# A change to a kernel

A Trainium2 kernel in Tile. Each change is traced through the code before it is run; then its result is given, and at the end why.

## The inputs

From the reference program:

~~~python
D_MODEL = 1024
BATCH = 1
SEQ = 1024
DEPTH = 1
DEC_BATCH = 8
DEC_SEQ = 4
PAST_LEN = 4096
PAGE_SIZE = 128
N_HEADS = 8
KV_HEADS = 2
GROUP = N_HEADS // KV_HEADS
HEAD_DIM = 64
Q_W = N_HEADS * HEAD_DIM
KV_W = KV_HEADS * HEAD_DIM
WINDOW = 128
REL_BUCKETS = 32
REL_MAX_DIST = 128
D_RNN = D_MODEL
RNN_BLOCKS = 16
RNN_BS = D_RNN // RNN_BLOCKS
CONV_W = 4
RG_C = 8.0
D_FF = 4 * D_MODEL
PLE_DIM = 256
EPS = 1e-6
NEG_INF = -1e30
IN_SIZES = (Q_W, KV_W, KV_W, D_RNN, D_RNN, D_MODEL, D_MODEL)
IN_COLS = sum(IN_SIZES)
IN_SPLITS = [int(s) for s in np.cumsum(IN_SIZES)[:-1]]
kernel_name = "hybrid_swa_sink_rglru_decode_step"
~~~

The reference program's inputs, by name, type and shape:

~~~text
x_prompt: float32 [1, 1024, 1024]
x_sample: float32 [8, 4, 1024]
cache_k_win: float32 [1, 8, 128, 2, 64]
cache_v_win: float32 [1, 8, 128, 2, 64]
state_conv: float32 [1, 8, 3, 1024]
state_h: float32 [1, 8, 1024]
p_prompt: float32 [1, 1, 1024, 256]
p_sample: float32 [1, 8, 4, 256]
rel_bias: float32 [32, 8]
norm1_g: float32 [1, 1024]
w_in: float32 [1, 1024, 4864]
q_norm_g: float32 [1, 64]
k_norm_g: float32 [1, 64]
sinks: float32 [1, 8]
w_o_attn: float32 [1, 512, 1024]
conv_w: float32 [1, 4, 1024]
conv_b: float32 [1, 1024]
rg_wa: float32 [1, 16, 64, 64]
rg_ba: float32 [1, 1024]
rg_wx: float32 [1, 16, 64, 64]
rg_bx: float32 [1, 1024]
rg_lambda: float32 [1, 1024]
w_o_rnn: float32 [1, 1024, 1024]
w_out: float32 [1, 1024, 1024]
norm2_g: float32 [1, 1024]
w_up: float32 [1, 1024, 4096]
w_down: float32 [1, 4096, 1024]
ple_norm_g: float32 [1, 1024]
w_ple_gate: float32 [1, 1024, 1024]
w_ple: float32 [1, 256, 1024]
~~~

## The kernel

This version passes the check below. Parts that the changes do not touch are left out, as marked.

~~~python
import heapq
import math
from collections import deque
from contextlib import ExitStack
import numpy as np
import concourse.bass as bass
import concourse.tile as tile
from concourse import mybir
from concourse._compat import with_exitstack
F32 = mybir.dt.float32
F32R = mybir.dt.float32r
AF = mybir.ActivationFunctionType
ALU = mybir.AluOpType
P = 128
D = 1024
KT = D // P
NP = 1024
NB, NT = 8, 4
NS = NB * NT
T = NP + NS
CW = T // 3
CH = [(c * CW, CW) for c in range(3)]
H, G, HD, WIN = 8, 2, 64, 128
QW, KVW = 512, 128
FF = 4096
PLE = 256
EPS = 1e-6
NEG = -1e30
UL = 384
OFF_K, OFF_V = QW, QW + KVW
OFF_XR = QW + 2 * KVW
OFF_GR, OFF_GA, OFF_GRL = OFF_XR + D, OFF_XR + 2 * D, OFF_XR + 3 * D
# ... lines 33 to 45 left out
def sample_mask():
    return np.where(np.arange(P)[:, None] // 16 == np.arange(NS)[None, :] // NT, 0.0, NEG).astype(np.float32)
class Flow:
    def __init__(self):
        self.now, self.count, self.queue = 0, 0, []
    def later(self, chunks, fn):
        heapq.heappush(self.queue, (self.now + chunks, self.count, fn))
        self.count += 1
    def run(self, steps, chunks=0):
        def resume():
            wait = next(steps, None)
            if wait is not None:
                self.later(wait, resume)
        self.later(chunks, resume)
    def step(self):
        self.now += 1
        while self.queue and self.queue[0][0] <= self.now:
            heapq.heappop(self.queue)[2]()
    def finish(self):
        while self.queue:
            self.step()
@with_exitstack
def trunk(ctx: ExitStack, tc: tile.TileContext, I, O):
    nc = tc.nc
    PE, ACT, DVE, POOL, SP = nc.tensor, nc.scalar, nc.vector, nc.gpsimd, nc.sync
    def f32(ap):
        return ap.bitcast(F32)
    ctx.enter_context(tc.manual_schedule())
    flow = Flow()
    pool = lambda name, bufs=1, **kw: ctx.enter_context(tc.tile_pool(name=name, bufs=bufs, **kw))
# ... lines 76 to 78 left out
    big = pool("big")
    early = tc.tile_pool(name="early", bufs=1)
# ... lines 81 to 84 left out
    def main_bank():
        return pm.tile([P, 512], F32, tag="m", name="m")
    def bank():
        return po.tile([P, 512], F32, tag="o", name="o")
    def chunk_tmp(tag, dt=F32, bufs=2):
        return late.tile([P, CW], dt, tag=tag, name=tag, bufs=bufs)
    coming, raws, ready = deque(), deque(), deque()
    def fetch():
        if coming:
            load, split = coming.popleft()
            raws.append((load(), split))
    def divide():
        if raws:
            raw, split = raws.popleft()
            ready.append(split(raw))
            fetch()
    def weights():
        divide()
        return ready.popleft()
    def split_w(raw, nk, low=DVE):
        hi = wpool.tile([P, KT, P], F32R, tag="wh", name="wh")
        lo = wpool.tile([P, KT, P], F32R, tag="wl", name="wl")
        ACT.copy(hi[:, :nk, :], raw[:, :nk, :])
        low.tensor_tensor(lo[:, :nk, :], raw[:, :nk, :], f32(hi[:, :nk, :]), op=ALU.subtract)
        return hi, lo
    def raw_tile():
        return wpool.tile([P, KT, P], F32, tag="wraw", name="wraw")
    def use_w(w, c0, nk=KT, r0=0, low=DVE):
        def load():
            raw = raw_tile()
            SP.dma_start(raw[:, :nk, :], w[r0:r0 + nk * P, c0:c0 + P].rearrange("(k p) c -> p k c", p=P))
            return raw
        coming.append((load, lambda raw: split_w(raw, nk, low)))
    def use_w_q(w, j):
        def load():
            raw = raw_tile()
            for g in range(G):
                c0 = (4 * g + j) * HD
                SP.dma_start(raw[:, :, g * HD:(g + 1) * HD], w[:, c0:c0 + HD].rearrange("(k p) c -> p k c", p=P))
            return raw
        coming.append((load, lambda raw: split_w(raw, KT)))
    def use_w_att(w, c0):
        def load():
            raw = raw_tile()
            for g in range(G):
                SP.dma_start(raw[g * HD:(g + 1) * HD, :4, :],
                             w[g * 256:(g + 1) * 256, c0:c0 + P].rearrange("(k p) c -> p k c", p=HD))
            return raw
        coming.append((load, lambda raw: split_w(raw, 4)))
    def use_w_rg(j):
        def load():
            raw = raw_tile()
            wr = raw[:, :2, :]
            POOL.memset(wr, 0.0)
            for i, name in enumerate(("rg_wa", "rg_wx")):
                for b in range(2):
                    o = slice(b * HD, (b + 1) * HD)
                    SP.dma_start(wr[o, i, o], I[name][0, 2 * j + b])
            return wr
        def split(wr):
            rg = big.tile([P, 4, P], F32R, tag="d5", name="rg")
            ACT.copy(rg[:, 0:2, :], wr)
            DVE.tensor_tensor(rg[:, 2:4, :], wr, f32(rg[:, 0:2, :]), op=ALU.subtract)
            return rg[:, 0:2, :], rg[:, 2:4, :]
        coming.append((load, split))
    def use_w_ple(j):
        def load():
            raw = raw_tile()[:, :2, :]
            SP.dma_start(raw, I["w_ple"][0, :, j * P:(j + 1) * P].rearrange("(k p) c -> p k c", p=P))
            return raw
        def split(raw):
            w = big.tile([P, 4, P], F32R, tag=("e7", "e0")[j % 2], name="wple")
            ACT.copy(w[:, 0:2, :], raw)
            DVE.tensor_tensor(w[:, 2:4, :], raw, f32(w[:, 0:2, :]), op=ALU.subtract)
            return w[:, 0:2, :], w[:, 2:4, :]
        coming.append((load, split))
    w_in = I["w_in"][0]
    GA_ORDER = (5, 0, 6, 4, 1, 2, 3, 7)
    use_w(w_in, OFF_K, low=POOL)
    use_w(w_in, OFF_V)
    for j in range(4):
# ... lines 166 to 184 left out
    for j in range(KT):
        gate, ple = lambda j=j: use_w(I["w_ple_gate"][0], j * P), lambda j=j: use_w_ple(j)
        for use in (gate, ple) if j < KT - 1 else (ple, gate):
            use()
    def product(ps, wk, xk, nk):
        for k in range(nk):
            wh, wl = wk(k)
            xh, xl = xk(k)
            PE.matmul(ps, wh, xh, start=k == 0, stop=False)
            PE.matmul(ps, wh, xl, start=False, stop=False)
            PE.matmul(ps, wl, xh, start=False, stop=k == nk - 1)
    def piece(w, xk, nk, c, epilogue, banks=main_bank):
        wh, wl = w
        t0, n = CH[c]
        ps = banks()[:, :n]
        product(ps, lambda k: (wh[:, k, :], wl[:, k, :]),
                lambda k: tuple(a[:, t0:t0 + n] for a in xk(k)), nk)
        epilogue(c, t0, n, ps)
    def linear(xk, nk, epilogue):
        w = weights()
        for c in range(3):
            piece(w, xk, nk, c, epilogue)
            flow.step()
    def rsqrt(r, ms, u):
        ACT.activation(r, ms, AF.Ln)
        ACT.activation(r, r, AF.Exp, scale=-0.5)
        newton(r, ms, u)
    def newton(r, ms, u):
        DVE.tensor_tensor(u, r, ms, op=ALU.mult)
        DVE.tensor_tensor(u, u, r, op=ALU.mult)
        DVE.scalar_tensor_tensor(r, u, 3.0, r, op0=ALU.subtract, op1=ALU.mult)
    ACT.preload_act_table_set("natural_log_exp_and_others")
    ident = const.tile([P, P], F32, name="ident")
    blk = const1.tile([P, P], F32R, name="blk")
    POOL.memset(f32(blk), 0.0)
    for g in range(G):
        POOL.memset(f32(blk[g * HD:(g + 1) * HD, g * HD:(g + 1) * HD]), 1.0)
    eps = const.tile([P, 1], F32, name="eps")
    POOL.memset(eps, EPS)
    xa = big.tile([P, KT, T], F32R, tag="a", name="xa")
    xb = big.tile([P, KT, T], F32R, tag="b", name="xb")
    g1 = big.tile([P, T], F32, tag="e5", name="g1")
    xp, xs = I["x_prompt"][0], I["x_sample"].rearrange("b t d -> (b t) d")
    tiles = [(t * P, P) for t in range(8)] + [(NP, NS)]
    def rows(prompt, sample, t0, n):
        return prompt[t0:t0 + n] if t0 < NP else sample
    cx = [big.tile([P, 4, T], F32, tag=f"c{i}", name=f"cx{i}") for i in range(2)]
    xin = [cx[1][:, t, :D] for t in range(4)]
    xin += [big.tile([P, T], F32, tag=f"e{t}", name="xt")[:, :D] for t in range(3)]
# ... lines 234 to 237 left out
    def load_x(t):
        t0, n = tiles[t]
        SP.dma_start(xin[t][:n], rows(xp, xs, t0, n))
    sums, root, tmp = (const1.tile([P, 9], F32, name=n) for n in ("sums", "root", "tmp"))
    POOL.memset(sums, 1.0)
    by_pool = (2, 3, 4, 6, 7)
    def squared(t):
        n = tiles[t][1]
        xt = xin[t][:n]
        ACT.activation(squares[:n], xt, AF.Square, accum_out=sums[:n, t:t + 1])
        if t in by_pool:
            POOL.tensor_tensor(xns[t][:n], xt, g1[:n, :D], op=ALU.mult)
    def roots(a, b):
        ms, r, u = (v[:, a:b] for v in (sums, root, tmp))
        DVE.tensor_scalar(ms, ms, 1.0 / D, EPS, op0=ALU.mult, op1=ALU.add)
        rsqrt(r, ms, u)
        DVE.tensor_scalar(r, r, -0.5, None, op0=ALU.mult)
    def scaled(t):
        n = tiles[t][1]
        xt, r = xns[t][:n], root[:n, t:t + 1]
        if t in by_pool:
            DVE.tensor_scalar(xt, xt, r, None, op0=ALU.mult)
        else:
            DVE.scalar_tensor_tensor(xt, xt, r, g1[:n, :D], op0=ALU.mult, op1=ALU.mult)
    def turned(t):
        t0, n = tiles[t]
        xn = xns[t]
        for h in range(2):
            ps = main_bank() if t == 1 else bank()
            pv = ps.rearrange("p (k t) -> p k t", k=4)[:, :, :n]
            for k in range(4):
                kk = 4 * h + k
                PE.transpose(pv[:, k, :], xn[:n, kk * P:(kk + 1) * P], ident[:n, :n])
            ACT.copy(xa[:, 4 * h:4 * h + 4, t0:t0 + n], pv)
            DVE.tensor_tensor(xb[:, 4 * h:4 * h + 4, t0:t0 + n], pv, f32(xa[:, 4 * h:4 * h + 4, t0:t0 + n]), op=ALU.subtract)
    def xnk(k):
        return xa[:, k, :], xb[:, k, :]
    def col(name, j, n=1):
        return vec[:, vec_at[name] + j:vec_at[name] + j + n]
    hg = const.tile([P, 2], F32, name="hg")
    qg, kg = hg[:, 0:1], hg[:, 1:2]
    sink = const.tile([P, H], F32, name="sink")
    vec = const.tile([P, 80], F32, name="vec")
    vec_at = {"g2": 0, "g3": 8, "cw": 16, "cb": 48, "ba": 56, "bx": 64, "lam": 72}
    def load_vectors():
        SP.dma_start(sink, I["sinks"][0].partition_broadcast(P))
        SP.dma_start(smask, I["c_smask"])
        vrow = const1.tile([P, P], F32, name="vrow")
        for key, name in (("g2", "norm2_g"), ("g3", "ple_norm_g"), ("cw", "conv_w"), ("cb", "conv_b"),
                          ("ba", "rg_ba"), ("bx", "rg_bx"), ("lam", "rg_lambda")):
            src = I[name][0]
            src = src.rearrange("w (j p) -> (w j) p", p=P) if key == "cw" else src.rearrange("(j p) -> j p", p=P)
            SP.dma_start(vrow[vec_at[key]:vec_at[key] + src.shape[0], :], src)
        yield 4
        ps = bank()
        PE.transpose(ps[:, :80], vrow[:80, :], ident[:80, :80])
        DVE.tensor_copy(vec, ps[:, :80])
    qh = big.tile([P, 4, T], F32R, tag="c0", name="qh")
    ql = big.tile([P, 4, T], F32R, tag="c1", name="ql")
    kh = [big.tile([P, T], F32R, tag=f"d{g}", name=f"kh{g}") for g in range(G)]
    kl = [big.tile([P, T], F32R, tag=f"d{2 + g}", name=f"kl{g}") for g in range(G)]
    for g in range(G):
        o = slice((1 - g) * HD, (2 - g) * HD)
        POOL.memset(f32(kh[g][o, :]), 0.0)
        POOL.memset(f32(kl[g][o, :]), 0.0)
    knew = const1.tile([P, NS], F32, name="knew")
    qnew = const1.tile([P, 4, NS], F32, name="qnew")
    vnew = const1.tile([NS, P], F32, name="vnew")
    def project_normalised(tag, gain, dest):
        raw = big.tile([P, T], F32, tag=tag, name="raw")
        def epilogue(c, t0, n, ps):
            i = project_normalised.count
            project_normalised.count += 1
            f = big.tile([P, 3, CW], F32, tag=("d6", "d7", "e4", "e5")[i % 2 if i < 4 else (i - 2) % 4], name="hn")
            parts = big.tile([P, 2, CW], F32R, tag=SQUARE_TAGS[i], name="parts")
            x, hi, lo = raw[:, t0:t0 + n], parts[:, 0, :n], parts[:, 1, :n]
            sq, ms, r = (f[:, k, :n] for k in range(3))
            ACT.copy(x, ps)
            ACT.activation(hi, x, AF.Square)
            POOL.tensor_tensor(sq, x, x, op=ALU.mult)
            POOL.tensor_tensor(lo, sq, f32(hi), op=ALU.subtract)
            def rest():
                b = bank()[:, :n]
                PE.matmul(b, blk, hi, start=True, stop=False)
                PE.matmul(b, blk, lo, start=False, stop=True)
                DVE.tensor_scalar(ms, b, 1.0 / HD, EPS, op0=ALU.mult, op1=ALU.add)
                ACT.activation(r, ms, AF.Ln)
                ACT.activation(r, r, AF.Exp, scale=-0.5)
                yield 1
                newton(r, ms, sq)
                DVE.scalar_tensor_tensor(x, x, gain, r, op0=ALU.mult, op1=ALU.mult)
                yield 1
                dest(c, t0, n, x)
            flow.run(rest(), 2)
        return epilogue
    project_normalised.count = 0
    SQUARE_TAGS = ("e3", "e7", "e3") + ("e0", "e1") * 4 + ("e0", "e7", "e2", "e7")
    def put_k(c, t0, n, kn):
        for g in range(G):
            o = slice(g * HD, (g + 1) * HD)
            ACT.copy(kh[g][o, t0:t0 + n], kn[o])
            DVE.tensor_tensor(kl[g][o, t0:t0 + n], kn[o], f32(kh[g][o, t0:t0 + n]), op=ALU.subtract)
        if c == 2:
            DVE.tensor_copy(knew, kn[:, n - NS:])
            flow.later(2, lambda: window_out(kn[:, n - NS - WIN:n - NS], knew, "k"))
    def window_out(last, new, which):
        ps = bank()
        PE.transpose(ps[:, :P], last, ident)
        PE.transpose(ps[:NS, P:2 * P], new, ident)
        w = const1.tile([P, 2, P], F32, tag="win", name="win", bufs=2)
        DVE.tensor_copy(w[:, 0, :], ps[:, :P])
        DVE.tensor_copy(w[:NS, 1, :], ps[:NS, P:2 * P])
        SP.dma_start(O[f"{which}_win_prompt"].rearrange("a b w g d -> (a b w) (g d)"), w[:, 0, :])
        out = O[f"{which}_win_sample"][0].rearrange("s w g d -> s w (g d)")
        SP.dma_start(out[:, WIN - NT:, :], w[:NS, 1, :])
        SP.dma_start(out[:, :WIN - NT, :], I[f"cache_{which}_win"][0, :, NT:].rearrange("s w g d -> s w (g d)"))
        if which == "v":
            DVE.tensor_copy(vnew, w[:NS, 1, :])
    s_dram = spill.tile([KT, P, T], F32, name="s_dram")
    def gate_r(j):
        st = stream.tile([P, T], F32, tag="st", name="sgr")
        linear(xnk, KT,
               lambda c, t0, n, ps: ACT.copy(st[:, t0:t0 + n], ps))
        SP.dma_start(s_dram[j], st)
    def put_q(j):
        def put(c, t0, n, qn):
            ACT.copy(qh[:, j, t0:t0 + n], qn)
            DVE.tensor_tensor(ql[:, j, t0:t0 + n], qn, f32(qh[:, j, t0:t0 + n]), op=ALU.subtract)
            if c == 2:
                DVE.tensor_copy(qnew[:, j, :], qn[:, n - NS:])
        return put
    relb = const1.tile([64, H], F32, name="relb")
    POOL.memset(relb, 0.0)
    POOL.memset(relb[32:33, :], NEG)
    sel = stream.tile([64, UL], F32, tag="st", name="sel")
    by_dist = big.tile([H, UL], F32, tag="d4", name="by_dist")
    rev = spill.tile([H, P * UL], F32, name="rev")
    NK = WIN + NS
    smask = const1.tile([P, NS], F32, name="smask")
    sb = const1.tile([P, G, NK], F32, name="sb")
    sk = const1.tile([P, G], F32, name="sk")
    bias = []
    def by_distance():
        ps = main_bank()
        PE.matmul(ps[:H, :UL], relb, sel, start=True, stop=True)
        return ps
    def by_distance_out(ps):
        DVE.tensor_copy(by_dist, ps[:H, :UL])
        SP.dma_start(rev.rearrange("h (p u) -> h p u", u=UL), by_dist.unsqueeze(1).to_broadcast([H, P, UL]))
    def biases():
        for g in range(G):
            b = big.tile([P, 4, 2 * WIN], F32, tag=f"e{g}", name=f"bias{g}")
            SP.dma_start(b, rev[4 * g:4 * g + 4, WIN - 1:WIN - 1 + P * (UL - 1)]
                         .rearrange("h (q u) -> q h u", u=UL - 1)[:, :, :2 * WIN])
            bias.append(b)
        few = stream.tile([NT * 4, G, WIN + NT + 1], F32, tag="st", name="few")
        for t in range(NT):
            o = slice(4 * t, 4 * t + 4)
            SP.dma_start(few[o, :, :WIN + NT], rev[:, WIN - 1 - t:2 * WIN - 1 - t + NT].rearrange("(g h) k -> h g k", g=G))
            SP.dma_start(few[o, :, WIN + NT:], I["sinks"][0].rearrange("(g h o) -> h g o", g=G, o=1))
        each = stream.tile([NT * 4, NB, NT * 4], F32, tag="st", name="each")
        POOL.tensor_copy(each, ident[:NT * 4, :NT * 4].unsqueeze(1).to_broadcast([NT * 4, NB, NT * 4]))
        yield 2
        ps = bank()[:, :G * (WIN + NT + 1)].rearrange("p (g k) -> p g k", g=G)
        PE.matmul(ps, each, few, start=True, stop=True)
        DVE.tensor_copy(sb[:, :, :WIN], ps[:, :, :WIN])
        DVE.tensor_copy(sk, ps[:, :, WIN + NT])
        for g in range(G):
            DVE.tensor_tensor(sb[:, g, WIN:].rearrange("p (s t) -> p s t", t=NT),
                              smask.rearrange("p (s t) -> p s t", t=NT),
                              ps[:, g, WIN:WIN + NT].unsqueeze(1).to_broadcast([P, NB, NT]), op=ALU.add)
    vt = stream.tile([P, T], F32, tag="st", name="vt")
    load_x(0)
# ... lines 411 to 419 left out
    for g in range(G):
        go = slice(g * HD, (g + 1) * HD)
        SP.dma_start(hg[go, 0:1], I["q_norm_g"][0].rearrange("(p o) -> p o", o=1))
        SP.dma_start(hg[go, 1:2], I["k_norm_g"][0].rearrange("(p o) -> p o", o=1))
    for t in range(4, 9):
        load_x(t)
    put_kraw = project_normalised("e6", kg, put_k)
    put_v = lambda c, t0, n, ps: ACT.copy(vt[:, t0:t0 + n], ps)
    held = []
    hold = lambda *a: held.append(a)
    def release(put):
        put(*held.pop(0))
# ... lines 432 to 447 left out
    turned(3)
    POOL.tensor_scalar(qg, qg, -0.5 * HD ** -0.5, None, op0=ALU.mult)
    POOL.tensor_scalar(kg, kg, -0.5, None, op0=ALU.mult)
    release(put_kraw)
    flow.step()
    piece(w_v, xnk, KT, 0, hold)
    dist = by_distance()
# ... lines 455 to 463 left out
    by_distance_out(dist)
    flow.step()
    piece(w_k, xnk, KT, 1, hold)
    scaled(6)
# ... lines 468 to 470 left out
    release(put_kraw)
    flow.step()
    piece(w_v, xnk, KT, 1, hold)
    turned(7)
    turned(8)
    release(put_v)
    flow.step()
    piece(w_k, xnk, KT, 2, put_kraw)
    divide()
    flow.step()
    piece(w_v, xnk, KT, 2, put_v)
    flow.step()
    vh = big.tile([P, 8, P], F32R, tag="d4", name="vh")
    vl = big.tile([P, 8, P], F32R, tag="d5", name="vl")
    def turn_v():
        for h in range(2):
            ps = bank()
            for t in range(4):
                PE.transpose(ps[:, t * P:(t + 1) * P], vt[:, (4 * h + t) * P:(4 * h + t + 1) * P], ident)
            pv = ps.rearrange("p (t d) -> p t d", t=4)
            ACT.copy(vh[:, 4 * h:4 * h + 4, :], pv)
            DVE.tensor_tensor(vl[:, 4 * h:4 * h + 4, :], pv, f32(vh[:, 4 * h:4 * h + 4, :]), op=ALU.subtract)
            yield 1
        window_out(vt[:, NP - WIN:NP], vt[:, NP:], "v")
    flow.run(turn_v(), 1)
    flow.run(load_vectors(), 0)
    flow.run(biases(), 11)
    for j, tag in enumerate(("e7", "e2", "e3", "e6")):
        linear(xnk, KT, project_normalised(tag, qg, put_q(j)))
    def attend(g):
        hs = slice(4 * g, 4 * g + 4)
        go = slice(g * HD, (g + 1) * HD)
        def logits(b):
            q0 = b * WIN
            k0 = max(0, q0 - WIN)
            nk = q0 + WIN - k0
            m, nm, den, es = (const1.tile([P, 4], F32, tag=f"{n}{g}", name=n, bufs=2) for n in ("mx", "nm", "den", "es"))
            S = big.tile([P, 4, 2 * WIN], F32, tag=f"e{2 + g}", name="S")
            for jp in range(2):
                ps = bank().rearrange("p (j k) -> p j k", j=2)
                for jj in range(2):
                    j = 2 * jp + jj
                    o = ps[:, jj, :nk]
                    PE.matmul(o, qh[:, j, q0:q0 + WIN], kh[g][:, k0:k0 + nk], start=True, stop=False)
                    PE.matmul(o, qh[:, j, q0:q0 + WIN], kl[g][:, k0:k0 + nk], start=False, stop=False)
                    PE.matmul(o, ql[:, j, q0:q0 + WIN], kh[g][:, k0:k0 + nk], start=False, stop=True)
                for jj in range(2):
                    j = 2 * jp + jj
                    o = ps[:, jj, :nk]
                    DVE.tensor_tensor_reduce(S[:, j, :nk], o, bias[g][:, j, 2 * WIN - nk:], 1.0, sink[:, 4 * g + j:4 * g + j + 1],
                                             op0=ALU.add, op1=ALU.max, accum_out=m[:, j:j + 1])
            DVE.tensor_scalar(nm, m, -1.0, None, op0=ALU.mult)
            for j in range(4):
                ACT.activation(S[:, j, :nk], S[:, j, :nk], AF.Exp, bias=nm[:, j:j + 1], accum_out=den[:, j:j + 1])
            DVE.tensor_tensor(es, sink[:, hs], nm, op=ALU.add)
            ACT.activation(es, es, AF.Exp)
            DVE.tensor_tensor(den, den, es, op=ALU.add)
            DVE.reciprocal(den, den)
            POOL.tensor_tensor(S[:, :, :nk], S[:, :, :nk], den.unsqueeze(2).to_broadcast([P, 4, nk]), op=ALU.mult)
            return S
        def turn(b, S):
            ph = big.tile([P, 2, 512], F32R, tag=f"e{4 + 2 * g}", name="ph")
            pl = big.tile([P, 2, 512], F32R, tag=f"e{5 + 2 * g}", name="pl")
            for kb in range(2 if b else 1):
                ps = bank()
                for j in range(4):
                    PE.transpose(ps[:, j * WIN:(j + 1) * WIN], S[:, j, kb * WIN:(kb + 1) * WIN], ident)
                ACT.copy(ph[:, kb, :], ps)
                DVE.tensor_tensor(pl[:, kb, :], ps, f32(ph[:, kb, :]), op=ALU.subtract)
            return ph, pl
        def values(b, ph, pl):
            q0 = b * WIN
            kts = [b - 1, b] if b else [b]
            ps = bank()
            for kb, kt in enumerate(kts):
                PE.matmul(ps, vh[:, kt, :], ph[:, kb, :], start=kb == 0, stop=False)
                PE.matmul(ps, vh[:, kt, :], pl[:, kb, :], start=False, stop=False)
                PE.matmul(ps, vl[:, kt, :], ph[:, kb, :], start=False, stop=kt == b)
            pv = ps[go].rearrange("p (j q) -> p j q", j=4)
            ACT.copy(qh[go, :, q0:q0 + WIN], pv)
            DVE.tensor_tensor(ql[go, :, q0:q0 + WIN], pv, f32(qh[go, :, q0:q0 + WIN]), op=ALU.subtract)
        S = logits(0)
        yield 2
        for b in range(8):
            pp = turn(b, S)
            if b < 7:
                S = logits(b + 1)
            yield 2 if b < 5 else 1
            values(b, *pp)
            if b < 7:
                yield 1
    def attend_samples():
        ck = big.tile([P, NB, P], F32, tag="e7", name="ck")
        cv = big.tile([P, NB, P], F32, tag="e6", name="cv")
        SP.dma_start(ck, I["cache_k_win"][0].rearrange("s w g d -> w s (g d)"))
        SP.dma_start(cv, I["cache_v_win"][0].rearrange("s w g d -> w s (g d)"))
        e4 = big.tile([P, T], F32, tag="e4", name="e4")
        S = e4[:, :G * NK].rearrange("p (g k) -> p g k", g=G)
        qa = [e4[:, 320 + g * P:320 + (g + 1) * P] for g in range(G)]
        ats = [e4[:, o:o + P] for o in (576, 320)]
        pt, ptn = (e4[:, o:o + n].rearrange("p (g k) -> p g k", g=G) for o, n in ((704, 2 * P), (0, 2 * P)))
        qz = []
        for g in range(G):
            go = slice(g * HD, (g + 1) * HD)
            z = big.tile([P, D], F32, tag=f"e{2 + g}", name="qz")
            POOL.memset(z, 0.0)
            POOL.memset(qa[g], 0.0)
            src = qnew[go].rearrange("p j (s t) -> p s t j", t=NT)
            POOL.tensor_copy(qa[g][go].rearrange("p (s t j) -> p s t j", s=NB, t=NT), src)
            step = P + NT * 4
            for s in range(NB):
                POOL.tensor_copy(z[go, s * step:s * step + NT * 4].rearrange("p (t j) -> p t j", t=NT), src[:, s])
            qz.append(z)
        yield 2
        kt = big.tile([P, NB, P], F32, tag="e5", name="kt")
        for h in range(2):
            ps = bank()
            for s in range(4):
                PE.transpose(ps[:, s * P:(s + 1) * P], ck[:, 4 * h + s, :], ident)
            ACT.copy(kt[:, 4 * h:4 * h + 4, :], ps.rearrange("p (s w) -> p s w", s=4))
        yield 1
        m, nm, den, es = (const1.tile([P, G], F32, tag="s" + n, name=n) for n in ("mx", "nm", "den", "es"))
        for g in range(G):
            c = slice(g, g + 1)
            ps = bank()
            for s in range(NB):
                PE.matmul(ps[:, :WIN], qz[g][:, s * P:(s + 1) * P], kt[:, s, :], start=s == 0, stop=s == NB - 1)
            PE.matmul(ps[:, WIN:NK], qa[g], knew, start=True, stop=True)
            DVE.tensor_tensor_reduce(S[:, g, :], ps[:, :NK], sb[:, g, :], 1.0, sk[:, c],
                                     op0=ALU.add, op1=ALU.max, accum_out=m[:, c])
            DVE.tensor_scalar(nm[:, c], m[:, c], -1.0, None, op0=ALU.mult)
            ACT.activation(S[:, g, :], S[:, g, :], AF.Exp, bias=nm[:, c], accum_out=den[:, c])
            ACT.activation(es[:, c], sk[:, c], AF.Exp, bias=nm[:, c])
            DVE.tensor_tensor(den[:, c], den[:, c], es[:, c], op=ALU.add)
            DVE.reciprocal(den[:, c], den[:, c])
            DVE.tensor_scalar(S[:, g, :], S[:, g, :], den[:, c], None, op0=ALU.mult)
            yield 1
        ps = bank()
        for g in range(G):
# ... lines 610 to 612 left out
        DVE.tensor_copy(ptn[:NS], ps[:NS, 2 * P:].rearrange("p (g k) -> p g k", g=G))
        yield 1
        ps = bank()
        PE.matmul(ps[:, :2 * P], vnew, ptn[:NS], start=True, stop=True)
        pv = ps[:, 2 * P:].rearrange("p (g k) -> p g k", g=G)
        for s in range(NB):
            if s == NB // 2:
                yield 1
            PE.matmul(pv[:, :, s * 16:(s + 1) * 16], cv[:, s, :], pt[:, :, s * 16:(s + 1) * 16], start=True, stop=True)
        yield 1
        for g in range(G):
            go = slice(g * HD, (g + 1) * HD)
            at = ats[g]
            DVE.tensor_copy(at[go], ps[go, g * P:(g + 1) * P])
            DVE.tensor_tensor(at[go], at[go], pv[go, g], op=ALU.add)
            av = at[go].rearrange("p (s t j) -> p s t j", s=NB, t=NT)
            hv = qh[go, :, NP:].rearrange("p j (s t) -> p s t j", t=NT)
            lv = ql[go, :, NP:].rearrange("p j (s t) -> p s t j", t=NT)
            for j in range(4):
                ACT.copy(hv[:, :, :, j], av[:, :, :, j])
                DVE.tensor_tensor(lv[:, :, :, j], av[:, :, :, j], f32(hv[:, :, :, j]), op=ALU.subtract)
    lam = col("lam", 0, KT)
    lt = const1.tile([P, 5, KT], F32, name="lt")
    la, ls, lz, lz2, lp = (lt[:, i, :] for i in range(5))
    nc8, nc16, pc8 = (const1.tile([P, KT], F32, name=n) for n in ("nc8", "nc16", "pc8"))
    def decay():
        DVE.tensor_scalar(la, lam, -1.0, None, op0=ALU.mult)
        DVE.tensor_tensor(ls, la, lam, op=ALU.max)
        ACT.activation(ls, ls, AF.Sigmoid, scale=-1.0)
        POOL.tensor_scalar(lz, ls, -1.0, 2.0, op0=ALU.mult, op1=ALU.add)
        yield 1
        DVE.reciprocal(lz, lz)
        POOL.tensor_tensor(lz, lz, ls, op=ALU.mult)
        POOL.tensor_tensor(lz2, lz, lz, op=ALU.mult)
        POOL.tensor_scalar(lp, lz2, 1.0 / 17, 1.0 / 15, op0=ALU.mult, op1=ALU.add)
        for d in (13, 11, 9, 7, 5, 3, 1):
            POOL.tensor_tensor(lp, lp, lz2, op=ALU.mult)
            POOL.tensor_scalar(lp, lp, 1.0 / d, None, op0=ALU.add)
            if d in (11, 5):
                yield 2
        POOL.tensor_tensor(lp, lp, lz, op=ALU.mult)
        DVE.tensor_scalar(la, la, 0.0, 8.0, op0=ALU.max, op1=ALU.mult)
        POOL.tensor_scalar(lp, lp, 16.0, None, op0=ALU.mult)
        POOL.tensor_tensor(pc8, lp, la, op=ALU.add)
        POOL.tensor_scalar(nc8, pc8, -1.0, None, op0=ALU.mult)
        POOL.tensor_scalar(nc16, pc8, -2.0, None, op0=ALU.mult)
    flow.run(decay(), 6)
    srow = stream.tile([P, T], F32, tag="st", name="srow")
    SP.dma_start(srow[:24, :D], I["state_conv"][0].rearrange("s w d -> (s w) d"))
    SP.dma_start(srow[24:32, :D], I["state_h"][0])
    state = const1.tile([P, KT, 36], F32, name="state")
    def turn_state():
        ps = bank()
        for j in range(KT):
            PE.transpose(ps[:, j * 32:(j + 1) * 32], srow[:32, j * P:(j + 1) * P], ident[:32, :32])
        DVE.tensor_copy(state[:, :, :32], ps[:, :KT * 32].rearrange("p (j s) -> p j s", j=KT))
    flow.later(2, turn_state)
    flow.run(attend(0), 3)
    flow.run(attend(1), 4)
    for j in range(KT):
        gate_r(j)
    flow.run(attend_samples(), 4)
    rnn, scans, scan_of = [], deque(), deque()
    def recur(j):
        xr = big.tile([P, T], F32, tag="d6", name="xr")
        xsp = const1.tile([P, NB, 7], F32, tag="xsp", name="xsp", bufs=2)
        POOL.memset(xr[:, 0:3], 0.0)
        def put_xr(c, t0, n, ps):
            if c < 2:
                ACT.copy(xr[:, 3 + t0:3 + t0 + n], ps)
            else:
                ACT.copy(xr[:, 3 + t0:3 + NP], ps[:, :n - NS])
                ACT.copy(xsp[:, :, 3:], ps[:, n - NS:].rearrange("p (s t) -> p s t", t=NT))
        POOL.tensor_copy(xsp[:, :, 0:3], state[:, j, :24].rearrange("p (s w) -> p s w", w=3))
        linear(xnk, KT, put_xr)
        xc = big.tile([P, T], F32, tag="d0", name="xc")
        xcs = xc[:, NP:].rearrange("p (s t) -> p s t", t=NT)
        cw = lambda i: col("cw", i * KT + j)
        ACT.activation(xc[:, :NP], xr[:, 3:3 + NP], AF.Identity, scale=cw(3), bias=col("cb", j))
        ACT.activation(xcs, xsp[:, :, 3:7], AF.Identity, scale=cw(3), bias=col("cb", j))
        for i in range(3):
            DVE.scalar_tensor_tensor(xc[:, :NP], xr[:, i:i + NP], cw(i), xc[:, :NP], op0=ALU.mult, op1=ALU.add)
            DVE.scalar_tensor_tensor(xcs, xsp[:, :, i:i + NT], cw(i), xcs, op0=ALU.mult, op1=ALU.add)
        POOL.tensor_copy(state[:, j, 32:35], xr[:, NP:NP + 3])
        POOL.tensor_copy(state[:, j, 0:24].rearrange("p (s w) -> p s w", w=3), xsp[:, :, 4:7])
        gl = big.tile([P, T], F32, tag=f"e{j}", name="gl")
        def gates():
            xh = big.tile([P, T], F32R, tag="d1", name="xch")
            xl = big.tile([P, T], F32R, tag="d2", name="xcl")
            ACT.copy(xh, xc)
            DVE.tensor_tensor(xl, xc, f32(xh), op=ALU.subtract)
            divide()
            yield 1
            wh, wl = ready.popleft()
            rt = big.tile([P, T], F32, tag="d3", name="rt")
            it = big.tile([P, T], F32, tag="d4", name="it")
            for i, (dst, bname) in enumerate(((rt, "ba"), (it, "bx"))):
                for c, (t0, n) in enumerate(CH):
                    b = bank()[:, :n]
                    product(b, lambda k: (wh[:, i, :], wl[:, i, :]), lambda k: (xh[:, t0:t0 + n], xl[:, t0:t0 + n]), 1)
                    ACT.activation(dst[:, t0:t0 + n], b, AF.Sigmoid, bias=col(bname, j))
                if i == 0:
                    yield 1
            a = big.tile([P, T], F32, tag="d7", name="a")
            a2 = big.tile([P, T], F32, tag="d1", name="a2")
            th = big.tile([P, T], F32, tag="d2", name="th")
# ... lines 719 to 721 left out
            POOL.tensor_tensor(it, it, xc, op=ALU.mult)
            yield 1
            DVE.scalar_tensor_tensor(th, a2, 1.0, th, op0=ALU.add, op1=ALU.mult)
            scans.append((a, th, it))
        def scan():
# ... lines 727 to 731 left out
            ah = const1.tile([P, NB], F32, tag="ah", name="ah")
            DVE.tensor_tensor(ah, a0, state[:, j, 24:32], op=ALU.mult)
            DVE.tensor_tensor(b0, b0, ah, op=ALU.add)
            DVE.memset(a0, 0.0)
            hh = big.tile([P, T], F32, tag="d4", name="hh")
            DVE.tensor_tensor_scan(hh, a, th, 0.0, op0=ALU.mult, op1=ALU.add)
            POOL.tensor_copy(state[:, j, 35:36], hh[:, NP - 1:NP])
            POOL.tensor_copy(state[:, j, 24:32], hh[:, NP:].rearrange("p (s t) -> p s t", t=NT)[:, :, NT - 1])
# ... lines 740 to 743 left out
        scan_of.append(scan)
        flow.run(gates(), 2)
        linear(xnk, KT,
               lambda c, t0, n, ps: ACT.activation(gl[:, t0:t0 + n], ps, AF.Gelu_apprx_tanh))
    for j in range(KT):
        recur(j)
    flow.later(3, lambda: scan_of.popleft()())
    A = [None] * KT
    for j in GA_ORDER:
        A[j] = big.tile([P, T], F32, tag=f"d{j}", name="A")
        linear(xnk, KT,
               lambda c, t0, n, ps: ACT.activation(A[j][:, t0:t0 + n], ps, AF.Sigmoid))
    ra = big.tile([P, KT, T], F32R, tag="a", name="ra")
    rb_ = big.tile([P, KT, T], F32R, tag="b", name="rb_")
    for j in range(KT):
        linear(lambda k: (qh[:, k, :], ql[:, k, :]), 4,
               lambda c, t0, n, ps: DVE.tensor_tensor(A[j][:, t0:t0 + n], A[j][:, t0:t0 + n], ps, op=ALU.mult))
        ACT.copy(ra[:, j, :], rnn[j])
        DVE.tensor_tensor(rb_[:, j, :], rnn[j], f32(ra[:, j, :]), op=ALU.subtract)
    def last_rows():
        crow = stream.tile([P, T], F32, tag="st", name="crow")
        for h in range(2):
            ps = bank()
            for j in range(4):
                PE.transpose(ps[:36, j * P:(j + 1) * P], state[:, 4 * h + j, :], ident)
            DVE.tensor_copy(crow[:36, h * 512:(h + 1) * 512], ps[:36, :])
        SP.dma_start(O["conv_prompt"][0, 0], crow[32:35, :D])
        SP.dma_start(O["conv_sample"][0].rearrange("s w d -> (s w) d"), crow[0:24, :D])
        SP.dma_start(O["h_prompt"][0], crow[35:36, :D])
        SP.dma_start(O["h_sample"][0], crow[24:32, :D])
    last_rows()
    early.__exit__(None, None, None)
    late = pool("late")
    ones = late.tile([P, P], F32, name="ones")
    POOL.memset(ones, 1.0)
    X = [None] * KT
    def residual(j):
        X[j] = big.tile([P, T], F32, tag=f"d{j}", name="X")
        xi = stream.tile([P, 8, P], F32, tag="st", name="xi")
        xj = late.tile([NS, P], F32, tag="xj", name="xj")
        SP.dma_start(xi, xp[:, j * P:(j + 1) * P].rearrange("(t p) d -> p t d", p=P))
        SP.dma_start(xj, xs[:, j * P:(j + 1) * P])
        yield 2
        for h in range(2):
            ps = bank()
            for t in range(4):
                PE.transpose(ps[:, t * P:(t + 1) * P], xi[:, 4 * h + t, :], ident)
            ACT.copy(X[j][:, h * 512:(h + 1) * 512], ps)
        ps = bank()
        PE.transpose(ps[:, :NS], xj, ident[:NS, :NS])
        ACT.copy(X[j][:, NP:], ps[:, :NS])
    mh = [big.tile([P, 4, T], F32R, tag=f"c{i}", name=f"mh{i}") for i in range(2)]
    ml = [None] * KT
    for j in range(KT):
        st = stream.tile([P, T], F32, tag="st", name="sin")
        SP.dma_start(st, s_dram[j])
        ACT.activation(st, st, AF.Sigmoid)
        ml[j] = big.tile([P, T], F32R, tag=f"e{j}", name="ml")
        def put_mix(c, t0, n, ps):
            o = slice(t0, t0 + n)
            DVE.tensor_tensor(st[:, o], st[:, o], ps, op=ALU.mult)
            POOL.tensor_tensor(st[:, o], st[:, o], A[j][:, o], op=ALU.add)
            hi = mh[j // 4][:, j % 4, o]
            ACT.copy(hi, st[:, o])
            DVE.tensor_tensor(ml[j][:, o], st[:, o], f32(hi), op=ALU.subtract)
        if j == KT - 1:
            first = residual(0)
# ... lines 811 to 813 left out
    x1a = big.tile([P, KT, T], F32R, tag="a", name="x1a")
    x1b = big.tile([P, KT, T], F32R, tag="b", name="x1b")
    ssq = late.tile([P, T], F32, name="ssq")
    def with_gain(j, gname, xh, xl, o, ssq):
        sq = chunk_tmp("t")
        n = o.stop - o.start
        x = X[j][:, o]
        if j == 0:
            POOL.tensor_tensor(ssq[:, o], x, x, op=ALU.mult)
        else:
            POOL.tensor_tensor(sq[:, :n], x, x, op=ALU.mult)
            POOL.tensor_tensor(ssq[:, o], ssq[:, o], sq[:, :n], op=ALU.add)
        g = col(gname, j)
        ACT.activation(xh[:, j, o], x, AF.Identity, scale=g)
        DVE.scalar_tensor_tensor(xl[:, j, o], x, g, f32(xh[:, j, o]), op0=ALU.mult, op1=ALU.subtract)
    def mean_square(ssq):
        for t0, n in CH:
            b = bank()[:, :n]
            PE.matmul(b, ones, ssq[:, t0:t0 + n], start=True, stop=True)
            DVE.tensor_scalar(ssq[:, t0:t0 + n], b, 1.0 / D, EPS, op0=ALU.mult, op1=ALU.add)
# ... lines 834 to 836 left out
        def put_x1(c, t0, n, ps):
            o = slice(t0, t0 + n)
            DVE.tensor_tensor(X[j][:, o], X[j][:, o], ps, op=ALU.add)
            with_gain(j, "g2", x1a, x1b, o, ssq)
# ... lines 841 to 843 left out
    NF = FF // P // 8
    x2a = x2b = None
    for f in range(NF):
        uh = [big.tile([P, 4, T], F32R, tag=f"c{i}", name=f"uh{i}") for i in range(2)]
        ul = [None] * 8
        for i in range(8):
            ul[i] = big.tile([P, T], F32R, tag=f"e{i}", name="ul")
            def put_up(c, t0, n, ps):
                o = slice(t0, t0 + n)
                st = stream.tile([P, 2, CW], F32, tag="st", name="rl")
                hi = uh[i // 4][:, i % 4, o]
                ACT.activation(st[:, 0, :n], ps, AF.Relu)
                POOL.tensor_tensor(st[:, 1, :n], st[:, 0, :n], st[:, 0, :n], op=ALU.mult)
                ACT.activation(hi, st[:, 0, :n], AF.Square)
                DVE.tensor_tensor(ul[i][:, o], st[:, 1, :n], f32(hi), op=ALU.subtract)
# ... lines 859 to 864 left out
        if f == NF - 1:
            ssq2 = stream.tile([P, T], F32, tag="st", name="ssq2")
            x2a = big.tile([P, KT, T], F32R, tag="a", name="x2a")
            x2b = big.tile([P, KT, T], F32R, tag="b", name="x2b")
        for j in range(KT):
            def put_down(c, t0, n, ps):
                o = slice(t0, t0 + n)
                DVE.tensor_tensor(X[j][:, o], X[j][:, o], ps, op=ALU.add)
                if f == NF - 1:
                    DVE.tensor_tensor(X[j][:, o], X[j][:, o], rms[:, o], op=ALU.mult)
                    with_gain(j, "g3", x2a, x2b, o, ssq2)
            linear(lambda k: (uh[k // 4][:, k % 4, :], ul[k]), KT, put_down)
    def norm3():
        mean_square(ssq2)
        ACT.preload_act_table_set("natural_log_exp_and_others")
        for t0, n in CH:
            o = slice(t0, t0 + n)
            rsqrt(rms[:, o], ssq2[:, o], chunk_tmp("t")[:, :n])
    flow.later(1, norm3)
    ph = big.tile([P, 2, T], F32R, tag="c0", name="pph")
    pl = big.tile([P, 2, T], F32R, tag="c1", name="ppl")
    pp, psm = I["p_prompt"][0, 0], I["p_sample"][0].rearrange("b t d -> (b t) d")
    def embedding():
        pis = [big.tile([P, 4, PLE], F32, tag=f"e{h}", name="pi") for h in range(2)]
        ps_ = big.tile([NS, PLE], F32, tag="e2", name="pis")
# ... lines 890 to 893 left out
        def split(o, ks, ps):
            ACT.copy(ph[:, ks, o], ps)
            DVE.tensor_tensor(pl[:, ks, o], ps, f32(ph[:, ks, o]), op=ALU.subtract)
        ps = bank()
# ... lines 898 to 912 left out
    def write_out(j, parts):
        for tt in parts:
            yo = big.tile([P, len(tt), P], F32, tag=f"e{next(yo_tags)}", name="yo")
            ps = bank()
            n = NS if tt[0] == 8 else P
            for i, t in enumerate(tt):
                PE.transpose(ps[:n, i * P:(i + 1) * P], X[j][:, t * P:t * P + n], ident)
            ACT.copy(yo[:n], ps[:n, :len(tt) * P].rearrange("p (t d) -> p t d", t=len(tt)))
            dst = rows(yp, ys, tt[0] * P, len(tt) * P)[:, j * P:(j + 1) * P]
            SP.dma_start(dst.rearrange("(t p) d -> p t d", p=n), yo[:n])
            yield 1
    yo_tags = iter(([5, 6, 1, 2] * KT)[:3 * (KT - 1)] + [6, 7, 3, 1, 2])
    for j in range(KT):
        gt = big.tile([P, T], F32, tag=f"e{3 + j % 2}", name="gt")
        last = j == KT - 1
        def put_gate(c, t0, n, ps):
            o = slice(t0, t0 + n)
            DVE.tensor_tensor(gt[:, o], ps, rms[:, o], op=ALU.mult)
            ACT.activation(gt[:, o], gt[:, o], AF.Sigmoid, scale=-0.5)
        def put_y(c, t0, n, ps):
            o = slice(t0, t0 + n)
            DVE.tensor_tensor(gt[:, o], gt[:, o], ps, op=ALU.mult)
            DVE.tensor_tensor(X[j][:, o], X[j][:, o], gt[:, o], op=ALU.add)
        def embedded(put):
            w = ready.popleft()
            for c in range(3):
                piece(w, lambda k: (ph[:, k, :], pl[:, k, :]), 2, c, put, banks=bank)
        held, first = [], []
        if last:
            embedded(lambda *a: first.append(a))
        def put_last(c, t0, n, ps):
            parts = [slice(i * n // (c or 1), (i + 1) * n // (c or 1)) for i in range(c or 1)]
            for put, src in ((put_gate, ps), (put_y, first[c][3])):
                for p in parts:
                    put(c, t0 + p.start, p.stop - p.start, src[:, p])
# ... lines 948 to 962 left out
_INS = ["x_prompt", "x_sample", "cache_k_win", "cache_v_win", "state_conv", "state_h", "p_prompt", "p_sample",
# ... lines 964 to 966 left out
_OUTS = [("y_prompt", (1, 1024, 1024)), ("y_sample", (8, 4, 1024)),
# ... lines 968 to 971 left out
def kernel(**inputs):
# ... lines 973 to 981 left out
    arrays, I, O = {}, {}, {}
    for name, a in given.items():
        arrays[f"in_{name}"] = a
        I[name] = nc.dram_tensor(f"in_{name}", a.shape, mybir.dt.from_np(a.dtype), kind="ExternalInput").ap()
    for name, shape in _OUTS:
        O[name] = nc.dram_tensor(f"out_{name}", shape, F32, kind="ExternalOutput").ap()
# ... lines 988 to 992 left out
~~~

## The check

Each version is built for the chip and then run in the instruction-level simulator with its race detector on. The run must end, and the outputs must be finite and agree with the reference within bounds. A version can fail by a data race, a semaphore race, a deadlock, NaN or inf, wrong values, a read of memory that it has not written, or a refusal by the build. The simulator fills memory that was never written with NaN and refuses most reads of bytes that still belong to an earlier tile. Tile gives a tile its slot at its first write; tiles of one tag take their slots in the order in which the code first writes them, while other ready work may be reordered; a deadlock over slots is found when the kernel is built.

## Change 1, to the kernel above

~~~diff
--- before.py
+++ after.py
@@ -296,10 +296,6 @@
     ql = big.tile([P, 4, T], F32R, tag="c1", name="ql")
     kh = [big.tile([P, T], F32R, tag=f"d{g}", name=f"kh{g}") for g in range(G)]
     kl = [big.tile([P, T], F32R, tag=f"d{2 + g}", name=f"kl{g}") for g in range(G)]
-    for g in range(G):
-        o = slice((1 - g) * HD, (2 - g) * HD)
-        POOL.memset(f32(kh[g][o, :]), 0.0)
-        POOL.memset(f32(kl[g][o, :]), 0.0)
     knew = const1.tile([P, NS], F32, name="knew")
     qnew = const1.tile([P, 4, NS], F32, name="qnew")
     vnew = const1.tile([NS, P], F32, name="vnew")
@@ -332,11 +328,16 @@
         return epilogue
     project_normalised.count = 0
     SQUARE_TAGS = ("e3", "e7", "e3") + ("e0", "e1") * 4 + ("e0", "e7", "e2", "e7")
+    def halves(g):
+        return slice(g * HD, (g + 1) * HD), slice((1 - g) * HD, (2 - g) * HD)
     def put_k(c, t0, n, kn):
         for g in range(G):
-            o = slice(g * HD, (g + 1) * HD)
-            ACT.copy(kh[g][o, t0:t0 + n], kn[o])
-            DVE.tensor_tensor(kl[g][o, t0:t0 + n], kn[o], f32(kh[g][o, t0:t0 + n]), op=ALU.subtract)
+            o, other = halves(g)
+            hi, lo = kh[g][:, t0:t0 + n], kl[g][:, t0:t0 + n]
+            ACT.copy(hi[o], kn[o])
+            ACT.copy(hi[other], kn[o])
+            DVE.tensor_tensor(lo[o], kn[o], f32(hi[o]), op=ALU.subtract)
+            POOL.tensor_tensor(lo[other], kn[o], f32(hi[o]), op=ALU.subtract)
         if c == 2:
             DVE.tensor_copy(knew, kn[:, n - NS:])
             flow.later(2, lambda: window_out(kn[:, n - NS - WIN:n - NS], knew, "k"))
@@ -361,8 +362,11 @@
         SP.dma_start(s_dram[j], st)
     def put_q(j):
         def put(c, t0, n, qn):
-            ACT.copy(qh[:, j, t0:t0 + n], qn)
-            DVE.tensor_tensor(ql[:, j, t0:t0 + n], qn, f32(qh[:, j, t0:t0 + n]), op=ALU.subtract)
+            for g, low in enumerate((DVE, POOL)):
+                o, other = halves(g)
+                both = (qh, ql)[g][:, j, t0:t0 + n]
+                ACT.copy(both[o], qn[o])
+                low.tensor_tensor(both[other], qn[o], f32(both[o]), op=ALU.subtract)
             if c == 2:
                 DVE.tensor_copy(qnew[:, j, :], qn[:, n - NS:])
         return put
@@ -480,16 +484,18 @@
     flow.step()
     piece(w_v, xnk, KT, 2, put_v)
     flow.step()
-    vh = big.tile([P, 8, P], F32R, tag="d4", name="vh")
-    vl = big.tile([P, 8, P], F32R, tag="d5", name="vl")
+    vs = [big.tile([P, 8, P], F32R, tag=f"d{4 + g}", name="vs") for g in range(G)]
     def turn_v():
         for h in range(2):
             ps = bank()
             for t in range(4):
                 PE.transpose(ps[:, t * P:(t + 1) * P], vt[:, (4 * h + t) * P:(4 * h + t + 1) * P], ident)
             pv = ps.rearrange("p (t d) -> p t d", t=4)
-            ACT.copy(vh[:, 4 * h:4 * h + 4, :], pv)
-            DVE.tensor_tensor(vl[:, 4 * h:4 * h + 4, :], pv, f32(vh[:, 4 * h:4 * h + 4, :]), op=ALU.subtract)
+            for g in range(G):
+                o, other = halves(g)
+                v = vs[g][:, 4 * h:4 * h + 4, :]
+                ACT.copy(v[:, :, o], pv[:, :, o])
+                DVE.tensor_tensor(v[:, :, other], pv[:, :, o], f32(v[:, :, o]), op=ALU.subtract)
             yield 1
         window_out(vt[:, NP - WIN:NP], vt[:, NP:], "v")
     flow.run(turn_v(), 1)
@@ -497,27 +503,25 @@
     flow.run(biases(), 11)
     for j, tag in enumerate(("e7", "e2", "e3", "e6")):
         linear(xnk, KT, project_normalised(tag, qg, put_q(j)))
-    def attend(g):
-        hs = slice(4 * g, 4 * g + 4)
-        go = slice(g * HD, (g + 1) * HD)
-        def logits(b):
+    def attend():
+        def logits(g, b):
             q0 = b * WIN
             k0 = max(0, q0 - WIN)
             nk = q0 + WIN - k0
+            hs = slice(4 * g, 4 * g + 4)
             m, nm, den, es = (const1.tile([P, 4], F32, tag=f"{n}{g}", name=n, bufs=2) for n in ("mx", "nm", "den", "es"))
             S = big.tile([P, 4, 2 * WIN], F32, tag=f"e{2 + g}", name="S")
             for jp in range(2):
                 ps = bank().rearrange("p (j k) -> p j k", j=2)
                 for jj in range(2):
                     j = 2 * jp + jj
-                    o = ps[:, jj, :nk]
-                    PE.matmul(o, qh[:, j, q0:q0 + WIN], kh[g][:, k0:k0 + nk], start=True, stop=False)
-                    PE.matmul(o, qh[:, j, q0:q0 + WIN], kl[g][:, k0:k0 + nk], start=False, stop=False)
-                    PE.matmul(o, ql[:, j, q0:q0 + WIN], kh[g][:, k0:k0 + nk], start=False, stop=True)
+                    q = (qh, ql)[g][:, j, q0:q0 + WIN]
+                    PE.matmul(ps[:, jj, :nk], q, kh[g][:, k0:k0 + nk], start=True, stop=False)
+                    PE.matmul(ps[:, jj, :nk], q, kl[g][:, k0:k0 + nk], start=False, stop=True)
                 for jj in range(2):
                     j = 2 * jp + jj
-                    o = ps[:, jj, :nk]
-                    DVE.tensor_tensor_reduce(S[:, j, :nk], o, bias[g][:, j, 2 * WIN - nk:], 1.0, sink[:, 4 * g + j:4 * g + j + 1],
+                    DVE.tensor_tensor_reduce(S[:, j, :nk], ps[:, jj, :nk], bias[g][:, j, 2 * WIN - nk:], 1.0,
+                                             sink[:, 4 * g + j:4 * g + j + 1],
                                              op0=ALU.add, op1=ALU.max, accum_out=m[:, j:j + 1])
             DVE.tensor_scalar(nm, m, -1.0, None, op0=ALU.mult)
             for j in range(4):
@@ -528,7 +532,7 @@
             DVE.reciprocal(den, den)
             POOL.tensor_tensor(S[:, :, :nk], S[:, :, :nk], den.unsqueeze(2).to_broadcast([P, 4, nk]), op=ALU.mult)
             return S
-        def turn(b, S):
+        def turn(g, b, S):
             ph = big.tile([P, 2, 512], F32R, tag=f"e{4 + 2 * g}", name="ph")
             pl = big.tile([P, 2, 512], F32R, tag=f"e{5 + 2 * g}", name="pl")
             for kb in range(2 if b else 1):
@@ -538,25 +542,36 @@
                 ACT.copy(ph[:, kb, :], ps)
                 DVE.tensor_tensor(pl[:, kb, :], ps, f32(ph[:, kb, :]), op=ALU.subtract)
             return ph, pl
-        def values(b, ph, pl):
-            q0 = b * WIN
+        def values(g, b, parts):
+            o, other = halves(g)
             kts = [b - 1, b] if b else [b]
             ps = bank()
             for kb, kt in enumerate(kts):
-                PE.matmul(ps, vh[:, kt, :], ph[:, kb, :], start=kb == 0, stop=False)
-                PE.matmul(ps, vh[:, kt, :], pl[:, kb, :], start=False, stop=False)
-                PE.matmul(ps, vl[:, kt, :], ph[:, kb, :], start=False, stop=kt == b)
-            pv = ps[go].rearrange("p (j q) -> p j q", j=4)
-            ACT.copy(qh[go, :, q0:q0 + WIN], pv)
-            DVE.tensor_tensor(ql[go, :, q0:q0 + WIN], pv, f32(qh[go, :, q0:q0 + WIN]), op=ALU.subtract)
-        S = logits(0)
-        yield 2
+                for part in parts:
+                    PE.matmul(ps, vs[g][:, kt, :], part[:, kb, :], start=kb == 0 and part is parts[0],
+                              stop=kt == b and part is parts[1])
+            ACT.copy(sums[o], ps[other])
+            DVE.tensor_tensor(sums[o], sums[o], ps[o], op=ALU.add)
+        def keep(b):
+            q = slice(b * WIN, (b + 1) * WIN)
+            v = sums.rearrange("p (j q) -> p j q", j=4)
+            ACT.copy(qh[:, :, q], v)
+            DVE.tensor_tensor(ql[:, :, q], v, f32(qh[:, :, q]), op=ALU.subtract)
+        sums = big.tile([P, 4 * WIN], F32, tag="d7", name="sums")
+        S = [None] * G
+        for g in range(G):
+            S[g] = logits(g, 0)
+            yield 1
         for b in range(8):
-            pp = turn(b, S)
-            if b < 7:
-                S = logits(b + 1)
-            yield 2 if b < 5 else 1
-            values(b, *pp)
+            parts = [None] * G
+            for g in range(G):
+                parts[g] = turn(g, b, S[g])
+                if b < 7:
+                    S[g] = logits(g, b + 1)
+                yield 1
+            for g in range(G):
+                values(g, b, parts[g])
+            keep(b)
             if b < 7:
                 yield 1
     def attend_samples():
@@ -667,8 +682,7 @@
             PE.transpose(ps[:, j * 32:(j + 1) * 32], srow[:32, j * P:(j + 1) * P], ident[:32, :32])
         DVE.tensor_copy(state[:, :, :32], ps[:, :KT * 32].rearrange("p (j s) -> p j s", j=KT))
     flow.later(2, turn_state)
-    flow.run(attend(0), 3)
-    flow.run(attend(1), 4)
+    flow.run(attend(), 2)
     for j in range(KT):
         gate_r(j)
     flow.run(attend_samples(), 4)
~~~

### Trace

1. Hunks in order.
   - Zero memsets of the unused halves of `kh`, `kl` (tags d0..d3) are removed.
   - `halves` is added. `put_k` writes both halves of `kh[g]`, `kl[g]`, one of them by POOL.
   - `put_q` packs group 0 in `qh` and group 1 in `ql`.
   - `vh`, `vl` become `vs[0]`, `vs[1]` (d4, d5), packed over columns.
   - `logits` does two matmuls instead of three and takes `g`. `turn` takes `g`.
   - `values` does two matmuls per key tile and adds the two PSUM halves into `sums` (d7, [128,512]). `keep` writes `qh`, `ql`.
   - One generator `attend()` starts at delay 2, replacing two at delays 3 and 4.

2. Are all bytes of `kh`, `kl` written without the memsets? For g=0, `hi[o]` is rows 0..63 and `hi[other]` rows 64..127; for g=1 they swap. `lo[o]` and `lo[other]` do the same. The chunks are 3 × 352 = 1056 = T, so every column is covered. The first reader is `logits`, far after the `put_k` calls. Covered.

3. Does the logit product keep its value? For g=0, `both` is `qh`: rows 0..63 hold hi(q0), rows 64..127 hold q0 − hi(q0). `kh[0]` holds hi(k0) twice, giving hi·hi + lo·hi. `kl[0]` holds lo(k0) twice, giving hi·lo + lo·lo. For g=1, `both` is `ql`: rows 64..127 are hi and rows 0..63 low, against `kh[1]`, `kl[1]` with both halves filled. The sum is the full q·k, one term better than before. `lo[other]` subtracts `hi[o]` from `kn[o]`, the matching rows.

4. Values: `vs[g][:, :, o]` holds hi(v_g) and `other` holds the remainder. A stationary column becomes an output row, so `ps[o]` = hi(v)·p and `ps[other]` = lo(v)·p. `ACT.copy(sums[o], ps[other])` and the add of `ps[o]` give v·p in the rows of group g. For b=0, kts=[0]: start on `parts[0]`, stop on `parts[1]`. For b=7, kts=[6,7]: start only at kb=0 with `parts[0]`, stop only at kt=7 with `parts[1]`. One group per bank, correctly opened. In `logits` the jj=0 group closes before jj=1 clears the bank's bits; the Trainium skill's PSUM page says that only bits are cleared, so the jj=0 data survives.

5. Are the operands legal? The VectorE subtraction into `both[other]` has both SBUF inputs starting at the same partition, so the VectorE hang rule on inputs in different quadrants is not met. `sums[o] + ps[o]` has one PSUM and one SBUF input. The added POOL instructions name only `kn`/`qn`, `kh`, `kl`, `ql`, all SBUF. Their output starts at partition 64 with inputs at 0, or the reverse. The Trainium skill says that core k works on its own 16 partitions and gives no rule against an output on another start partition; this stays a small risk. The ACT copies that cross halves are 64 partitions from 0 or 64, inside 128.

6. Does `keep` destroy queries still needed? `keep(b)` writes columns 128b..128b+127 of both tensors. `logits(0,b)` and `logits(1,b)` were both issued earlier. The next logits, b+2 for each group, read other columns. Having the logits of both groups for block b before `keep(b)` is needed here, since each tensor now holds one whole group; the code does so.

7. Timing of the start. Let T0 be `flow.now` at `flow.run(turn_v(), 1)`, and N = T0+12 after the four q linears. For j=3, chunk c, the epilogue is at T0+9+c, `rest` at +2, newton at +3, `dest` at +4: N+1, N+2, N+3. `logits(0,0)` at N+2 needs columns 0..127, in chunk 0, written at N+1. `biases` starts at T0+11 and appends `bias`; `sink` is loaded at T0+1. The last `put_k` is at T0+2. Is S on e2 too early? i=13 parts (e2) are read at T0+12 = N; raw j=1 (e2) is finished before that. For e3, raw j=2 is last read at T0+12, and S of g=1 comes at N+3. Free.

8. New schedule: turn(0,b) at N+4+3b, turn(1,b) at N+5+3b, values and keep at N+6+3b. First: N+4, N+5, N+6. Middle b=3: N+13, N+14, N+15; logits for b=4 precede it, so q chunk 1 and chunk 2 (N+3) are long written. Last: N+25, N+26, N+27. First use of e4, e5 is N+4; hn i=12 ends at N and i=13 at N+1. First use of e6, e7 is N+5; raw j=3 (e6) ends at N+3 and parts i=14 (e7) at N+1. `ph`, `pl` of both groups survive until N+6+3b, and the next turn is N+7+3b.

9. Tag d7: `sums` is first written at N+6. hn uses d7 at i=11, epilogue T0+8, newton T0+11, so it is done. The next d7 is `a` in `gates`: `recur(0)` begins at N+24, its linear ends at N+27, `gates` starts at N+29 and reaches `a` at N+31. `keep(7)` at N+27 is earlier in code.

10. The end now falls at N+27 instead of N+26. Does a reuse get ahead?
   - d0: `xc` is written after the linear at N+27; the last `kh` read is logits(1,7) at N+23. d1..d3 follow at N+29 or later.
   - d4: `it` at N+30, last `vs[0]` read N+27.
   - e6, e7: `attend_samples` is queued at N+24 with delay 4, so N+28.
   - e0: `gl` after N+27, last bias read N+22.

11. d5 is the tightest: `rg` is written by a `divide()`, and `vs[1]` is read until N+27. The queue order of the weights is partly left out. Pops come as xr0 (N+24), gl0 (N+27), rg0 (N+30). A split of `rg` at the N+24 call would also have preceded the previous version's `vl` reads up to N+26, which passed. The next `divide()` is in `weights()` for gl0, after the step to N+27 has already run `values(1,7)`. No `divide()` lies between N+24 and there, so the extra chunk fits.

12. Names: `sums` inside `attend` is local to it, and `squared`, `roots` keep the outer tile. `vh`, `vl` have no printed reader left. `ps` tiles rotate through `bank()` and each is drained soon after its matmuls. Space: `sums` is 2048 bytes in a slot that already holds 4224-byte tiles.

13. No fault was found. The riskiest new access is the read of `vs[1]` (d5) and `sums` (d7) at N+27; it is closed by `linear(xnk, KT, put_xr)` stepping to N+27 before the next `weights()` and `gates`. The cross-half POOL write is the other residual risk. The forecast is a pass.

Verdict before the run: it passes the check (chance of passing: 85 in 100).

### Result

The version passed the check.

## Why change 1 passed

A near version deadlocked:

~~~text
DeadlockException: Deadlock detected!
Tile xr_2749 (needed by I-2751, InstMemset from kernel.py::693) is waiting for a slot of tag 'd6' of pool 'big' (bufs=1); all of that tag's slots are held by sums_1292.
Tile wraw_2901 (needed by I-2902, InstDMACopy from kernel.py::115) is waiting for a slot of tag 'wraw' (without tag= or offset=, a tile's tag is its name) of pool 'weights' (bufs=2); all of that tag's slots are held by wraw_2558, wraw_2757.
If the tiles on a line above must be live at the same time, raise bufs= for their tag or give some of them another tag.
  line 1002, in kernel: with _tile.TileContext(nc) as tc:
~~~

From that version to this one:

~~~diff
--- before.py
+++ after.py
@@ -558,5 +558,5 @@
             ACT.copy(qh[:, :, q], v)
             DVE.tensor_tensor(ql[:, :, q], v, f32(qh[:, :, q]), op=ALU.subtract)
-        sums = big.tile([P, 4 * WIN], F32, tag="d6", name="sums")
+        sums = big.tile([P, 4 * WIN], F32, tag="d7", name="sums")
         S = [None] * G
         for g in range(G):
~~~

The easiest place to break was the life of `sums`. `attend()` resumes at N+2, and its last `values` and `keep(7)` run at N+27. The eight `gate_r` linears move the flow only from N to N+24, where `recur(0)` starts and issues `POOL.memset(xr[:, 0:3], 0.0)` on tag "d6", before its own `linear(xnk, KT, put_xr)` steps to N+27.

The line that keeps it right is `sums = big.tile([P, 4 * WIN], F32, tag="d7", name="sums")`. The last "d7" `hn` (i=11) is done at T0+11, which is N-1, and `sums` is first written at N+6. The next "d7" tile, `a` in `gates`, comes at N+31, after `keep(7)`.

The near version differs only in tag="d6". Its message says `xr_2749`, needed by I-2751, an InstMemset, waits while `sums_1292` holds the slot. The uses of `sums` that would free it stand later in code than that memset. The wait of `wraw_2901` is likely a consequence: the queues behind the stuck memset stop draining weights.

The rule is that tiles of one tag in a bufs=1 pool are first written in code order, and a slot frees only after the last use. It comes from the check's description and the message.

The trace in hindsight. The forecast was right. Step 9 decided it: it dates `sums` (N+6 to N+27) against `a` (N+31) on "d7". It did not consider "d6", where `xr` arrives at N+24.

Step 10 is false in "`it` at N+30": the tile is named then, but its first write, for i=1, follows the yield at N+31; the margin over `vs[0]`'s last read at N+27 only grows.

Step 11 partly rested on the left-out weight queue. The result settles that "d5" causes no deadlock. It also settles, for build and simulator, the POOL writes across halves in step 5; on a chip they are not run.

To carry over. When a change adds a long-lived tile to a shared single-slot tag, compare the chunk of its last deferred use with the point in code where the next tile of that tag is first written. Here a memset before a `linear` came three chunks too early for "d6".
